# Two-layer transformer encoder with Winograd-form feed-forward and four attention groups

A Trainium2 kernel in Tile, and a series of changes to it. Each change is traced through the code, then its result is given.

Each of two layers runs `ffn`, `mixer` and `ffn` on x, held as four SBUF tiles of 128 tokens. The float32 matmul operands are split into a high and a low part, and in `ffn` TensorE adds three products of these parts. `ffn` forms the gate and up projections for 11 pairs of column blocks by seven block products over the al tiles, keeps the 22 results as H tiles, splits them again in `hparts` and runs the down projection into eight banks. `layer_norm` or `norm_to_al` then updates x, and `to_xT` or `to_al` prepares the operands of the next part. Dependencies between engines are derived from tile accesses; what the code itself settles is the order of the writes and how many slots each tag has.

## The inputs

The reference program's inputs, by name, type and shape:

~~~text
x: float32 [1, 512, 1024]
w_in: float32 [2, 1024, 2208]
win_sink: float32 [2, 4]
mla_q_norm: float32 [2, 256]
mla_w_uq: float32 [2, 256, 384]
mla_kv_norm: float32 [2, 128]
mla_w_ukv: float32 [2, 128, 512]
ax_q_norm: float32 [2, 64]
ax_k_norm: float32 [2, 64]
diff_lambda: float32 [2, 4, 32]
diff_subln: float32 [2, 64]
w_out: float32 [2, 1024, 1024]
ffn_w_gu: float32 [2, 2, 1024, 5632]
ffn_w_down: float32 [2, 2, 2816, 1024]
ln_g: float32 [2, 3, 1024]
ln_b: float32 [2, 3, 1024]
~~~

## The kernel

This version passes the check below. Parts that the changes do not touch are left out, as marked.

~~~python
import collections
import math
from contextlib import ExitStack
import numpy as np
import concourse.bass as bass
import concourse.tile as tile
from concourse import mybir
from concourse._compat import with_exitstack
F32 = mybir.dt.float32
F32R = mybir.dt.float32r
AF = mybir.ActivationFunctionType
ALU = mybir.AluOpType
AX = mybir.AxisListType
PSUM = bass.MemoryType.PSUM
P = 128
DM = 1024
S = 512
NT = S // P
DEPTH = 2
FF = 2816
NC = FF // P
KD = DM // P
ALPHA = (2 * DEPTH) ** 0.25
EPS = 1e-5
A0, B0, C0, D0 = 0, 512, 928, 1440
INV_A = 1.0 / ALPHA
FD = DM // 2
ROPE_SCALE = 96 ** -0.5
def shape_constants():
    f = np.float32
    p = np.arange(P)
    ident = np.eye(P, dtype=f)
    nd_d = -np.abs(p[:, None] + 384 - np.arange(896)[None, :]).astype(f)
    da = np.abs(p[:, None] + 128 - np.arange(384)[None, :])
    nd_a = np.where(da <= 128, -da.astype(np.float64), -1e30).astype(f)
    inv = (10000.0 ** (-np.arange(0, 32, 2, dtype=np.float64).astype(f).astype(np.float64) / 32)).astype(f)
    def cs(pos):
        ang = pos.astype(f)[:, None] * inv[None, :]
        ang = ang.astype(f).astype(np.float64)
        return np.cos(ang).astype(f), np.sin(ang).astype(f)
    pos = np.arange(S)
    cr, sr = cs(pos // 64)
    cc, sc = cs(pos % 64)
    cos_c = np.concatenate([cr, cr, cc, cc], 1)
    sin_c = np.concatenate([-sr, sr, -sc, sc], 1)
    cb, sb = cs(pos)
    cos_b = np.concatenate([cb, cb], 1)
    sin_b = np.concatenate([-sb, sb], 1)
    nat = lambda t: np.ascontiguousarray(t.reshape(NT, P, -1).transpose(1, 0, 2).reshape(P, -1)).astype(f)
    qs = f(ROPE_SCALE)
    cos_bt = np.ascontiguousarray(np.tile((cos_b * qs).T, (4, 1))).astype(f)
    sin_bt = np.ascontiguousarray(np.tile((sin_b * qs).T, (4, 1))).astype(f)
    sc_a = [[0.125 * 2.0 ** (2 * j + pp // 64 + 1) for j in range(2)] for pp in range(P)]
    sc_d = [[32 ** -0.5 * 2.0 ** (4 + 2 * j + pp // 64 + 1) for j in range(2)] for pp in range(P)]
    scales = np.concatenate([np.array(sc_a), np.array(sc_d)], 1).astype(f)
    return {
        "ident": ident, "nd_d": nd_d, "nd_a": nd_a,
        "cos_c": nat(cos_c), "sin_c": nat(sin_c),
        "cos_k": nat(cos_b), "sin_k": nat(sin_b),
        "cos_bt": cos_bt, "sin_bt": sin_bt, "scales": scales,
    }
@with_exitstack
def tile_encoder(ctx: ExitStack, tc: tile.TileContext, d: dict, out: bass.AP):
    nc = tc.nc
    ve, se, ge, te = nc.vector, nc.scalar, nc.gpsimd, nc.tensor
    def pool(name, bufs=1, **kw):
        return ctx.enter_context(tc.tile_pool(name=name, bufs=bufs, **kw))
    cst, st, raw, whi, wlo, blk, sm = (pool("cst"), pool("state"), pool("raw"), pool("whi"), pool("wlo"),
                                       pool("blk"), pool("small"))
    ps = pool("ps", 2, space=PSUM)
    RAW, WB = 3, 4
    BUFS = {"v": 8, "st": 8, "kr": 1, "hl": 10, "nat": 4, "tb": 3, "o": 2, "od": 1, "o2": 2, "p": 6, "oT": 8}
    NPT = 4
    LAG = 3
    BUDGET = {"C": 2.4, "D": 2.95, "A": 2.95, "B": 1.4, None: 2.95}
    HURRY = 30
    NA = 3
    def load(dst, src):
        nc.sync.dma_start(dst, src)
    def block(tag, name, dt=F32, width=512):
        return blk.tile([P, width], dt, tag=tag, name=name, bufs=BUFS[tag])
    BANKS = {"s": 2, "pt": 2, "pj": 3, "pv": 1}
    def bank(tag, name):
        return ps.tile([P, 512], F32, tag=tag, name=name, bufs=BANKS[tag])
    def bank4(tag, name):
        return bank(tag, name).rearrange("p (t c) -> p t c", c=P)
    pe = [0.0]
    def tr(o, a):
        te.transpose(o, a, ident)
        pe[0] += P / 2400.0
    const = {}
    for n in ("ident", "nd_d", "nd_a", "scales"):
        t = cst.tile(list(d[n].shape), F32, name=n)
# ... lines 94 to 96 left out
    mhalf = cst.tile([P, 24], F32, name="mhalf")
    ve.memset(mhalf, -0.5)
    x = [st.tile([P, DM], F32, name=f"x{t}") for t in range(NT)]
    xT = {}
    def new_xT():
        for hl in "hl":
            for g in range(2):
                xT[hl, g] = st.tile([P, 4, 512], F32R, tag="xT", name=f"xT{hl}{g}", bufs=4)
    def xk(hl, k, sl=slice(0, 512)):
        return xT[hl, k // 4][:, k % 4, sl]
    def turned_x(t):
        bs = []
        for g in range(2):
            b = bank4("pt", "xtp")
            for k in range(4):
                tr(b[:, k], x[t][:, (4 * g + k) * P:(4 * g + k + 1) * P])
            bs.append(b)
            yield g, b
    def to_xT(t):
        for g, b in turned_x(t):
            h = xT["h", g][:, :, t * P:(t + 1) * P]
            se.copy(h, b)
            ve.tensor_tensor(xT["l", g][:, :, t * P:(t + 1) * P], b, h.bitcast(F32), op=ALU.subtract)
    al = {}
    kept = {}
    def new_al():
        kept.clear()
        for n in (4, 5, 6, 7):
            t = st.tile([P, 8, 256], F32R, tag="xT", name=f"al{n}", bufs=4)
            al[n] = [(t[:, 0:4], t[:, 4:8], 0, 4)]
        for n, tag in ((1, "st"), (2, "st"), (3, "v")):
            al[n] = []
            for k0 in (0, 2):
                h, l = (block(tag, f"al{n}", F32R).rearrange("p (k c) -> p k c", k=2) for _ in range(2))
                al[n].append((h, l, k0, 2))
    def alk(n, hl, k):
        for h, l, k0, nk in al[n]:
            if k0 <= k < k0 + nk:
                return (h if hl == "h" else l)[:, k - k0]
    def al_split(n, i, src, sign=1.0):
        for h, l, k0, nk in al[n]:
            cs = slice(i * P, (i + 1) * P)
            v = src[:, k0:k0 + nk]
            if sign == 1.0:
                se.copy(h[:, :, cs], v)
                ve.tensor_tensor(l[:, :, cs], v, h[:, :, cs].bitcast(F32), op=ALU.subtract)
            else:
                se.activation(h[:, :, cs], v, AF.Copy, scale=sign)
                ve.scalar_tensor_tensor(l[:, :, cs], v, sign, h[:, :, cs].bitcast(F32), op0=ALU.mult, op1=ALU.subtract)
    def b4(tag, name):
        return block(tag, name).rearrange("p (t c) -> p t c", c=P)
    def to_al(t, gt=None):
        i = t % 2
        def whole(g, b, tag, name):
            o = b4(tag, name)
            if gt is None:
                se.copy(o, b)
                return o, o
            for k in range(4):
                kk = 4 * g + k
                se.activation(o[:, k], b[:, k], AF.Identity, bias=gt[:, 1, kk:kk + 1], scale=gt[:, 0, kk:kk + 1])
            return o, o
        if t < 2:
            for g, b in turned_x(t):
                kept[g, i], b = whole(g, b, "hl", "ac")
                al_split(1 + g, i, b, -1.0)
            return
        turned = list(turned_x(t))
        a22, b1 = whole(*turned[1], "tb", "a22")
        if gt is None:
            b0 = turned[0][1]
            t7 = b4("tb", "t7")
        else:
            t7, b0 = whole(*turned[0], "tb", "t7")
        t5 = b4("tb", "t5")
        ve.tensor_tensor(t5, b0, a22, op=ALU.subtract)
        al_split(5, i, t5)
        ve.tensor_tensor(t7, b0, kept[0, i], op=ALU.subtract)
        t6 = kept[0, i]
        ve.tensor_tensor(t6, t6, t5, op=ALU.subtract)
        al_split(6, i, t6)
        al_split(7, i, t7)
        al_split(4, i, b1, -1.0)
        t3 = kept[1, i]
        ve.tensor_tensor(t3, t3, t6, op=ALU.subtract)
        al_split(3, i, t3)
    def wsplit(r, n, view, lo=None, pieces=1):
        h = whi.tile([P, DM], F32R, tag="h", name="wh", bufs=WB)
        l = wlo.tile([P, DM], F32R, tag="l", name="wl", bufs=WB)
        return split_into(h, l, r, n, view, lo, pieces)
    def split_into(h, l, r, n, view, lo, pieces):
        for i in range(pieces):
            q = slice(i * n // pieces, (i + 1) * n // pieces)
            if 2 * i % pieces == 0:
                w = slice(q.start, q.start + n // min(2, pieces))
                se.copy(h[:, w], r[:, w])
            (lo or ve).tensor_tensor(l[:, q], r[:, q], h[:, q].bitcast(F32), op=ALU.subtract)
        return view(h), view(l)
    def unit_rows(src, lo=None):
        r = raw.tile([P, DM], F32, tag="r", name="wr", bufs=RAW)
        load(r, src)
        return wsplit(r, DM, lambda a: a, lo)
    def unit_cols(srcs, lo=None, pieces=1, early=False):
        r = raw.tile([P, DM], F32, tag="r", name="wr", bufs=RAW)
# ... lines 201 to 207 left out
        if early:
            h, l = (blk.tile([P, DM], F32R, tag="pt", name="we", bufs=NPT) for _ in range(2))
            return split_into(h, l, r, k * n, v, lo, pieces)
        return wsplit(r, k * n, v, lo, pieces)
    def cols_of(w):
        return w.rearrange("(k p) f -> p k f", p=P)
    def mm(o, a, b, start, stop, **kw):
        te.matmul(o, a, b, start=start, stop=stop, **kw)
        n = 1
        for w in b.shape[1:]:
            n *= w
        pe[0] += n / 2400.0
    def proj_t(b, wh, wl, tok=slice(0, S)):
        b = b[:, tok]
        for k in range(KD):
            mm(b, wh[:, k], xk("h", k, tok), k == 0, False)
            mm(b, wh[:, k], xk("l", k, tok), False, False)
        for k in range(KD):
            mm(b, wl[:, k], xk("h", k, tok), False, k == KD - 1)
    def evac_high(b, h, scale=None):
        if scale is None:
            se.copy(h, b)
        else:
            se.activation(h, b, AF.Identity, scale=scale)
    def evac_low(b, h, l, scale=None):
        if scale is None:
            ve.tensor_tensor(l, b, h.bitcast(F32), op=ALU.subtract)
        else:
            ve.scalar_tensor_tensor(l, b, scale, h.bitcast(F32), op0=ALU.mult, op1=ALU.subtract)
    def evac(b, h, l, scale=None):
        evac_high(b, h, scale)
        evac_low(b, h, l, scale)
    def gain_tiles(l, i, tags=("hl",) * 4):
        out_ = []
        for n in range(2):
            for w in ("ln_g", "ln_b"):
                t = block(tags[len(out_)], w)
                load(t, d[w][l, i, n * FD:(n + 1) * FD].partition_broadcast(P))
                out_.append(t)
        return out_
    def layer_norm(t, accs, c, gb, shared=False):
        stt = sm.tile([P, 2, 6], F32, tag="bn", name="bn", bufs=2)
        xs = [x[t][:, n * FD:(n + 1) * FD] for n in range(2)]
        for n in range(2):
            ve.scalar_tensor_tensor(xs[n], accs[n], c * INV_A, xs[n], op0=ALU.mult, op1=ALU.add)
        for n in range(2):
            ve.bn_stats(stt[:, n], xs[n])
        rs, mv = norm_factors(stt)
        both = range(1 if shared else 2)
        for n in both:
            ve.scalar_tensor_tensor(xs[n], xs[n], mv[:, 0:1], gb[2 * n], op0=ALU.subtract, op1=ALU.mult)
        if shared:
            ge.tensor_scalar(rs[:, 0:1], mv[:, 0:1], rs[:, 1:2], -1.0, op0=ALU.mult, op1=ALU.mult)
            se.activation(xs[1], xs[1], AF.Identity, bias=rs[:, 0:1], scale=rs[:, 1:2])
            ge.tensor_tensor(xs[1], xs[1], gb[2], op=ALU.mult)
            ge.tensor_tensor(xs[1], xs[1], gb[3], op=ALU.add)
        for n in both:
            ve.scalar_tensor_tensor(xs[n], xs[n], rs[:, 1:2], gb[2 * n + 1], op0=ALU.mult, op1=ALU.add)
    def norm_factors(stt):
        mv = sm.tile([P, 2], F32, tag="mv", name="mv", bufs=2)
        ve.bn_aggr(mv, stt)
        rs = sm.tile([P, 2], F32, tag="rs", name="rs", bufs=2)
        ve.tensor_scalar(rs[:, 0:1], mv[:, 1:2], 1.0, EPS * INV_A * INV_A, op0=ALU.mult, op1=ALU.add)
        ge.tensor_tensor(rs[:, 1:2], rs[:, 0:1], mhalf[:, 0:1], op=ALU.pow)
        return rs, mv
    gained = []
    def norm_to_al(t, accs, c, l, i):
        if t == 0:
            gt = sm.tile([P, 2, 8], F32, tag="gt", name="gt", bufs=1)
            load(gt, d["ln_t"][l, i])
            gained[:] = [gt]
        stt = sm.tile([P, 2, 6], F32, tag="bn", name="bn", bufs=2)
        xs = [x[t][:, n * FD:(n + 1) * FD] for n in range(2)]
        for n in range(2):
            ve.scalar_tensor_tensor(xs[n], accs[n], c * INV_A, xs[n], op0=ALU.mult, op1=ALU.add)
            ve.bn_stats(stt[:, n], xs[n])
        rs, mv = norm_factors(stt)
        ve.tensor_scalar(rs[:, 0:1], mv[:, 0:1], rs[:, 1:2], -1.0, op0=ALU.mult, op1=ALU.mult)
        for n in range(2):
            se.activation(xs[n], xs[n], AF.Identity, bias=rs[:, 0:1], scale=rs[:, 1:2])
        to_al(t, gained[0])
        if t == NT - 1:
            gained.append(gain_tiles(l, i, ("tb", "tb", "tb", "hl")))
    def gain_later(t):
        for n in range(2):
            xs = x[t][:, n * FD:(n + 1) * FD]
            ve.tensor_tensor(xs, xs, gained[1][2 * n], op=ALU.mult)
            ve.tensor_tensor(xs, xs, gained[1][2 * n + 1], op=ALU.add)
    TAIL = 4
    NB = NC // 2
    HSLOTS = ["oT"] * 8 + ["nat"] * 4 + ["tb"] * 3 + ["hl"] * 6 + ["v"]
    TMP = ["o", "o", "od", "o2", "o2", "kr"]
    def ffn(l, f, last, to_next):
        wgu = cols_of(d["ffn_w_gu"][l, f])
        wd = d["ffn_w_down"][l, f]
        ring = {"raw": 0, "tmp": 0}
        slots = list(HSLOTS)
        H = []
        def raw_tile(name):
            ring["raw"] += 1
            if ring["raw"] % 7 in (1, 3, 5):
                return raw.tile([P, DM], F32, tag="r", name=name, bufs=RAW)
            return blk.tile([P, DM], F32, tag="pt", name=name, bufs=NPT)
        def tmp(name):
            ring["tmp"] += 1
            return block(TMP[ring["tmp"] % len(TMP)], name)
        def parts4(r, early=None):
            if early is None:
                h = whi.tile([P, DM], F32R, tag="h", name="wh", bufs=WB)
                lo = wlo.tile([P, DM], F32R, tag="l", name="wl", bufs=WB)
                pieces = [(h, lo, 0, 4)]
            else:
                pieces = [(block(early, "we", F32R), block(early, "we", F32R), k0, 2) for k0 in (0, 2)]
            out_ = []
            for h, lo, k0, nk in pieces:
                q = slice(k0 * 256, (k0 + nk) * 256)
                se.copy(h, r[:, q])
                ve.tensor_tensor(lo, r[:, q], h.bitcast(F32), op=ALU.subtract)
                out_.append(tuple(w.rearrange("p (k c) -> p k c", c=256) for w in (h, lo)) + (k0, nk))
            return out_
        def product(n, o, w, first):
            for c in range(2):
                seq = []
                for h, lo, k0, nk in w:
                    for k in range(nk):
                        seq += [(h, k, k0 + k, "h"), (h, k, k0 + k, "l")]
                for h, lo, k0, nk in w:
                    for k in range(nk):
                        seq.append((lo, k, k0 + k, "h"))
                for m, (a, k, kk, hl) in enumerate(seq):
                    mm(o[:, c], a[:, k, c * P:(c + 1) * P], alk(n, hl, kk), first and c == 0 and m == 0,
                       c == 1 and m == len(seq) - 1, skip_group_check=True)
        class Pair:
            def __init__(self, j):
                self.j, self.w, self.r = j, {}, {}
            def load(self, gate=True, up=True):
                j = self.j
                for n, k, u in ((11, 0, 0), (21, 1, 0), (12, 0, 1), (22, 1, 1)):
                    if not (up if u else gate):
                        continue
                    self.r[n] = raw_tile(f"b{n}")
                    load(self.r[n].rearrange("p (k c) -> p k c", k=4),
                         wgu[:, 4 * k:4 * k + 4, u * FF + j * 256:u * FF + (j + 1) * 256])
                return self
            def prep12(self, early=(None, None)):
                self.w[1] = parts4(self.r[11], early[0])
                self.w[2] = parts4(self.r[21], early[1])
                return self
            def prep_rest(self):
                r = self.r
                add = lambda o, a, b: ve.tensor_tensor(o, a, b, op=ALU.add)
                add(r[11], r[11], r[12])
                self.w[5] = parts4(r[11])
                t2 = raw_tile("t2")
                add(t2, r[11], r[22])
                self.w[6] = parts4(t2)
                add(r[12], r[12], r[22])
                self.w[7] = parts4(r[12])
                self.w[3] = parts4(r[22])
                add(r[21], r[21], t2)
                self.w[4] = parts4(r[21])
                return self
            def bank(self, tag, name):
                return bank(tag, name).rearrange("p (c t) -> p c t", c=2)
            def run12(self):
                self.a = self.bank("s", "ga")
                product(1, self.a, self.w[1], True)
                self.s1 = tmp("s1").rearrange("p (c t) -> p c t", c=2)
                se.copy(self.s1, self.a)
                b = self.bank("pj", "gb")
                product(2, b, self.w[2], True)
                ve.tensor_tensor(self.s1, b, self.s1, op=ALU.add)
            def run_rest(self):
                v3 = lambda t: t.rearrange("p (c t) -> p c t", c=2)
                a = self.a
                c = self.bank("pj", "gc")
                product(5, c, self.w[5], True)
                p5 = v3(tmp("p5"))
                se.copy(p5, c)
                product(6, a, self.w[6], False)
                u2 = v3(tmp("u2"))
                se.copy(u2, a)
                product(7, a, self.w[7], False)
                ve.tensor_tensor(p5, a, p5, op=ALU.add)
                product(3, c, self.w[3], False)
                se.activation(self.s1, self.s1, AF.Silu, scale=-1.0)
                ve.tensor_tensor(u2, c, u2, op=ALU.add)
                product(4, a, self.w[4], False)
                h0 = v3(block(slots.pop(0), "h0"))
                ve.tensor_tensor(h0, self.s1, u2, op=ALU.mult)
                s2 = v3(tmp("s2"))
                se.activation(s2, a, AF.Silu, scale=-1.0)
                h1 = v3(block(slots.pop(0), "h1"))
                ve.tensor_tensor(h1, s2, p5, op=ALU.mult)
                H.append((h0, h1))
        p0, p1 = Pair(0), Pair(1)
        if opening:
            opening.pop(0)()
            p0.load().prep12(("p", "nat"))
            p0.run12()
            opening.pop(0)()
        else:
            p0.load().prep12(("p", "nat"))
            p0.run12()
        p1.load(up=False).prep12()
        p1.run12()
        if opening:
            opening.pop(0)()
        p0.prep_rest()
        p0.run_rest()
        p1.load(gate=False).prep_rest()
        p1.run_rest()
        for j in range(2, NB):
            p = Pair(j).load().prep12().prep_rest()
            p.run12()
            p.run_rest()
            if gained and j < 6:
                gain_later(j - 2)
            if j == 6:
                gained.clear()
                gb = gain_tiles(l, 2 * f)
        acc = [[bank(tag, f"acc{t}{n}") for n, tag in enumerate(two)]
               for t, two in enumerate((("pt", "pt"), ("pv", "pj"), ("pj", "pj"), ("s", "s")))]
        hparts = {}
        def h_of(c, t):
            j = c // 2
            if j not in hparts:
                tag = ("p", "v")[j % 2] if c < NC - TAIL else "oT"
                hparts[j] = []
                for src in H[j]:
                    hh, hl = (block(tag, n, F32R).rearrange("p (c t) -> p c t", c=2) for n in ("hh", "hl"))
                    se.copy(hh, src)
                    ve.tensor_tensor(hl, src, hh.bitcast(F32), op=ALU.subtract)
                    hparts[j].append((hh, hl))
            return tuple(w[:, c % 2, (t % 2) * P:(t % 2 + 1) * P] for w in hparts[j][t // 2])
        def down(t, c, w, ns=range(2)):
            wh, wl = w
            hh, hl = h_of(c, t)
            for n in ns:
                sl = slice(n * FD, (n + 1) * FD)
                mm(acc[t][n], hh, wh[:, sl], c == 0, False)
                mm(acc[t][n], hl, wh[:, sl], False, False)
                mm(acc[t][n], hh, wl[:, sl], False, c == NC - 1)
        for c in range(NC - TAIL):
            w = unit_rows(wd[c * P:(c + 1) * P])
            for t in range(NT):
                down(t, c, w)
        ws = [unit_rows(wd[c * P:(c + 1) * P]) for c in range(NC - TAIL, NC)]
        if to_next:
            (to_next[0] if len(to_next) > 1 else new_al)()
        for t in range(NT):
            for n in range(2):
                for i in range(TAIL):
                    down(t, NC - TAIL + i, ws[i], (n,))
            if to_next and len(to_next) == 1:
                to_next[0](t, acc[t], 0.5, l, 2 * f)
                continue
            layer_norm(t, acc[t], 0.5, gb, last and t == NT - 2)
            if last:
                for n in range(2 if t == NT - 1 else 1):
                    sl = slice(n * FD, (n + 1) * FD) if t == NT - 1 else slice(0, DM)
                    load(out[0, t * P:(t + 1) * P, sl], x[t][:, sl])
            else:
                to_next[1](t)
    def shifted(dst, src):
        load(dst.bitcast(F32), src.bitcast(F32))
    def v_tiles(tag="v"):
        return [block(tag, f"v{kb}", F32R).rearrange("p (h c) -> p h c", c=P) for kb in range(NT)]
    def v_evac(vt, src, n, dup=1, lo=None):
        s3 = src.rearrange("p (h c) -> p h c", c=64)
        for par in range(2):
# ... lines 479 to 481 left out
            ve.tensor_copy(hs, sv)
            (lo or ge).tensor_tensor(dst[:, :, 64 - 64 * par:128 - 64 * par], sv, hs.bitcast(F32), op=ALU.subtract)
    def settle(tag, o, width):
        c = block(tag, "nat", F32, width)
        se.copy(c, o[:, :width])
        return c
    def stat():
        return sm.tile([P, 4], F32, tag="l4", name="l4", bufs=14)
    def keys_of(i, band):
        return (max(0, i - 1), min(NT, i + 2)) if band else (0, NT)
    def rms_pow(dst, ss, n, k):
        ge.tensor_scalar(dst, ss, 1.0 / n, EPS, op0=ALU.mult, op1=ALU.add)
        ge.tensor_tensor(dst, dst, mhalf[:, :k], op=ALU.pow)
    def up(o, wh, wl, src):
        n = len(src)
        for k in range(n):
            mm(o, wh(k), src[k][0], k == 0, False)
            mm(o, wh(k), src[k][1], False, False)
        for k in range(n):
            mm(o, wl(k), src[k][0], False, k == n - 1)
    class Head:
        def __init__(self, gn, j, par, scores, v_of, slope=None, band=False, sink=None):
            self.gn, self.j, self.par, self.scores, self.v_of = gn, j, par, scores, v_of
            self.slope, self.band, self.sink = slope, band, sink
    class Block:
        def __init__(self, head, i):
            self.h, self.i = head, i
            self.k0, self.k1 = keys_of(i, head.band)
            self.n = (self.k1 - self.k0) * P
    def scores_of(b):
        b.sb = []
        for score in b.h.scores:
            sb = bank("s", "sc")[:, :b.n]
            score(sb, b.i, slice(b.k0 * P, b.k1 * P))
            b.sb.append(sb)
    def max_of(b):
        h, b.l, b.m, b.p = b.h, stat(), stat(), []
        for w, sb in enumerate(b.sb):
            p = block("p", "p")[:, :b.n]
            m = b.m[:, w:w + 1]
            if h.slope is None:
                ve.tensor_reduce(m, sb, AX.X, ALU.max, negate=True)
            else:
                if h.band:
                    o = P if b.i == 0 else 0
                    nd = const["nd_a"][:, o:o + b.n]
                else:
                    nd = const["nd_d"][:, 384 - P * b.i:896 - P * b.i]
                ve.tensor_tensor_reduce(p, sb, nd, -h.slope, h.sink[0] if h.sink else 3.0e38, ALU.add, ALU.min, m)
            b.p.append(p)
    def exp_of(b):
        h = b.h
        for w, (sb, p) in enumerate(zip(b.sb, b.p)):
            src, sign = (sb, 1.0) if h.slope is None else (p, -1.0)
            se.activation(p, src, AF.Exp, bias=b.m[:, w:w + 1], scale=sign, accum_out=b.l[:, w:w + 1])
        if h.sink:
            se.activation(b.l[:, 2:3], b.m[:, 0:1], AF.Exp, bias=h.sink[1], scale=1.0)
    def factors_of(b):
        h, l = b.h, b.l
        if h.sink:
            ve.tensor_tensor(l[:, 0:1], l[:, 0:1], l[:, 2:3], op=ALU.add)
        if len(b.p) == 1:
            ve.reciprocal(l[:, 3:4], l[:, 0:1])
            ge.tensor_scalar(b.p[0], b.p[0], l[:, 3:4], 1.0, op0=ALU.mult, op1=ALU.mult)
        else:
            ve.reciprocal(l[:, 2:3], l[:, 1:2])
            ve.reciprocal(h.r8[:, b.i, h.par:h.par + 1], l[:, 0:1])
            ge.tensor_scalar(l[:, 3:4], l[:, 2:3], l[:, 0:1], h.nlam, op0=ALU.mult, op1=ALU.mult)
    def combine(b):
        ge.tensor_scalar(b.p[1], b.p[1], b.l[:, 3:4], 1.0, op0=ALU.mult, op1=ALU.mult)
        ge.tensor_tensor(b.p[0], b.p[0], b.p[1], op=ALU.add)
    def turn(b):
        h = b.h
        if b.i % 2 == 0:
            h.pts = [blk.tile([P, NT, 256], F32R, tag="pt", name=f"pt{hl}", bufs=NPT) for hl in "hl"]
        b.pts = h.pts
        b.tb = bank4("pt", "ptb")
        for kb in range(b.k0, b.k1):
            tr(b.tb[:, kb], b.p[0][:, (kb - b.k0) * P:(kb - b.k0 + 1) * P])
    def turned_high(b):
        e = b.i % 2
        b.ph, b.pl = (t[:, b.k0:b.k1, e * P:(e + 1) * P] for t in b.pts)
        se.copy(b.ph, b.tb[:, b.k0:b.k1])
    def turned_low(b):
        ve.tensor_tensor(b.pl, b.tb[:, b.k0:b.k1], b.ph.bitcast(F32), op=ALU.subtract)
# ... lines 567 to 581 left out
    def join(h, o2):
        main = slice(64 * h.par, 64 * h.par + 64)
        small = slice(64 - 64 * h.par, 128 - 64 * h.par)
        se.copy(o2[main], h.pv[small])
        ve.tensor_tensor(o2[main], o2[main], h.pv[main], op=ALU.add)
    def mixer(l):
        win = cols_of(d["w_in"][l])
        negsink = sm.tile([P, 4], F32, tag="sink", name="sink", bufs=1)
        nsink = sm.tile([P, 4], F32, tag="nsink", name="nsink", bufs=1)
# ... lines 591 to 598 left out
        le = sm.tile([P, 4], F32, tag="le", name="le", bufs=1)
# ... lines 600 to 605 left out
        gd = sm.tile([P, 2], F32, tag="gd", name="gd", bufs=1)
# ... lines 607 to 634 left out
        EARLY = 4
        raws, parts_of, state = {}, {}, {"load": 0, "split": 0, "free": 0}
        ON_POOL = (5, 6, 7)
        NOW = 9
        side = collections.deque()
        def lo_of(i):
            return ve if i not in ON_POOL else ge
        def sorted_parts(u, h, lo, views, src):
            for a, b_ in views:
                def f(a=a, b_=b_):
                    se.copy(a(h), b_(src))
                    ge.tensor_tensor(a(lo), b_(src), a(h).bitcast(F32), op=ALU.subtract)
                side.append((u, f))
        def split_early(i, r):
            hs, ls = [], []
            for which, keep in ((0, hs), (1, ls)):
                if i < 2:
                    t = blk.tile([P, 2, 512], F32R, tag="pt", name="we", bufs=NPT)
# ... lines 653 to 660 left out
        def split_later(u, r, n, view):
            h = whi.tile([P, DM], F32R, tag="h", name="wh", bufs=WB)
            lo = wlo.tile([P, DM], F32R, tag="l", name="wl", bufs=WB)
# ... lines 664 to 673 left out
        def side_step(n):
            for _ in range(min(n, len(side))):
                side.popleft()[1]()
        def parts(u):
            while any(v == u for v, _ in side):
                side.popleft()[1]()
            return parts_of[u]
        def unit_load():
# ... lines 682 to 684 left out
            r = raw.tile([P, DM], F32, tag="r", name="wr", bufs=RAW)
# ... lines 686 to 702 left out
        def unit_split():
# ... lines 704 to 706 left out
            if u_spec[u][0] == "uq":
                h, lo = (pl.tile([P, DM], F32R, tag=tg, name="wq", bufs=WB).rearrange("p (k n) -> p k n", k=2)
# ... lines 709 to 715 left out
            elif u_spec[u][0] == "ukv":
                h, lo = (pl.tile([P, DM], F32R, tag=tg, name="wk", bufs=WB) for pl, tg in ((whi, "h"), (wlo, "l")))
# ... lines 718 to 729 left out
        def unit_free(n=1):
            state["free"] += n
            fill_units()
# ... lines 733 to 741 left out
        def flush_second():
            while second:
                second.popleft()()
        def take(item=None):
            _, nb, f1, f2 = item or later.popleft()
            if f1:
                f1()
            if f2 or nb:
                second.append(lambda: (f2 and f2(), out_banks.__setitem__(0, out_banks[0] - nb)))
        def flush():
            while later or second:
                while later:
                    take()
                flush_second()
        def defer(f1, f2=None, banks=1):
            later.append((now[0], banks, f1, f2))
# ... lines 758 to 765 left out
        def g_natural(name, width, done, n=2, more=0):
            us = [u for u in order if u[0] == name]
            for t0 in range(0, NT, n):
# ... lines 769 to 784 left out
                for e in range(n):
                    done(t0 + e, bs[e], int(e >= more))
        def g_part(u, scale, to):
            wh, wl = parts(u)
            o = pj("pjt")
# ... lines 790 to 795 left out
            defer_parts(o, scale, lambda v: to.__setitem__(u, v))
        def defer_parts(o, scale, give, tag="hl", banks=1):
            v = []
            def high():
                v.extend(block(tag, "ph", F32R) for _ in range(2))
                evac_high(o, v[0], scale)
            def low():
                evac_low(o, *v, scale)
                give(tuple(v))
# ... lines 805 to 813 left out
        def cost(b):
            return {"C": 2, "D": 2, "A": 2, "B": 3}[b.h.gn] * b.n / 2400.0
        def run(gen):
            for y in gen:
                if y == "sync":
                    flush()
            flush()
        oT, part = {}, {}
        def oT_tiles(gn, j):
            oT[gn, j] = tuple(block("oT", f"oT{gn}{j}{hl}", F32R) for hl in "hl")
            return oT[gn, j]
        def g_out(gns, done=None, ts=range(NT)):
            ks = [(gn, j) for gn in gns for j in range(2)]
            us = [("o" + gn, j) for gn in gns for j in range(2)]
            for t in ts:
                tt = slice(t * P, (t + 1) * P)
                accs = []
                for n in range(2):
                    acc = pj("op")
                    accs.append(acc)
                    sl = slice(n * FD, (n + 1) * FD)
                    for i, (kk, u) in enumerate(zip(ks, us)):
                        wh, wl = parts(u)
                        oh, ol = oT[kk]
                        mm(acc, oh[:, tt], wh[:, sl], i == 0, False)
                        mm(acc, ol[:, tt], wh[:, sl], False, False)
                        mm(acc, oh[:, tt], wl[:, sl], False, i == len(ks) - 1)
                        yield
                    if done is None:
                        defer(None, lambda t=t, sl=sl, acc=acc: add_out(x[t][:, sl], acc))
                if done is not None:
                    defer(None, lambda t=t, accs=accs: done(t, accs), 2)
        def add_out(xs, acc):
            ve.scalar_tensor_tensor(xs, acc, INV_A, xs, op0=ALU.mult, op1=ALU.add)
        def stack_d(h):
# ... lines 849 to 883 left out
        def score_d(h, m):
            def f(sb, i, ks):
                qs, k1 = stack["D", h, m]
                mm(sb, qs[:96, i * P:(i + 1) * P], k1[:96, ks], True, True)
            return f
# ... lines 889 to 893 left out
        gqk = sm.tile([P, 2, 2, 64], F32, tag="gqk", name="gqk", bufs=1)
# ... lines 895 to 911 left out
        ssc = sm.tile([P, NT, 6], F32, tag="ssc", name="ssc", bufs=1)
        def c_done(t, o, nb):
            defer(lambda: c_post(t, o), None, nb)
# ... lines 915 to 928 left out
                    def part(a, w):
                        return a.rearrange("p (h a w c) -> p h a w c", h=6, a=2, w=2)[:, h0:h1, :, w]
# ... lines 931 to 939 left out
        ktab = sm.tile([P, 2, NT, 32], F32, tag="ktab", name="ktab", bufs=1)
# ... lines 941 to 943 left out
        krn = sm.tile([P, NT, 32], F32, tag="krn", name="krn", bufs=1)
        def x_done(t, o, nb):
            defer(lambda: x_post(t, o), None, nb)
        def x_post(t, o):
# ... lines 948 to 950 left out
            tm = sm.tile([P, 32], F32, tag="ktm", name="ktm", bufs=2)
# ... lines 952 to 977 left out
        gb = sm.tile([P, 3], F32, tag="gb", name="gb", bufs=1)
# ... lines 979 to 983 left out
        ssb = sm.tile([P, NT, 2], F32, tag="ssb", name="ssb", bufs=1)
# ... lines 985 to 1002 left out
        def v_a(t):
            va.append(block("v", "va", F32R).rearrange("p (h c) -> p h c", c=P))
            v_evac(va[t], yv[t], 2, dup=2, lo=ve)
        bp = {}
        def v_b(src):
            v = block("v", "vb", F32R).rearrange("p (h c) -> p h c", c=P)
            v_evac(v, src, 4)
            vb.append(v)
# ... lines 1011 to 1032 left out
        def g_one(o, wh, wl, src):
            up(o, lambda k: wh[k], lambda k: wl[k], src)
            yield
# ... lines 1036 to 1042 left out
            def high():
                vq.extend(block("nat", "qn", F32R) for _ in range(2))
                se.activation(vq[0], oq, AF.Copy, scale=ROPE_SCALE)
            def low():
                ve.scalar_tensor_tensor(vq[1], oq, ROPE_SCALE, vq[0].bitcast(F32), op0=ALU.mult, op1=ALU.subtract)
                bp["q", j] = vq
# ... lines 1049 to 1052 left out
        def stack_b(h):
            stack64(("B", h), bp["q", h // 2], (h % 2,), bp["k", h // 2], h % 2)
            qq = block("st", "qq", F32R)
            for ee, a in enumerate((0, 1, 0)):
                shifted(qq[32 * ee:32 * ee + 32], bp["qr"][a][32 * h:32 * h + 32])
            stack["Br", h] = qq
        passed = set()
        def mark(name):
            defer(lambda: None, lambda: passed.add(name), 0)
# ... lines 1062 to 1136 left out
        def at(tick, f):
            events.setdefault(tick, []).append(f)
        def after(mark, f):
            def g(tick):
                reach(tick, mark)
                f()
            return g
# ... lines 1144 to 1152 left out
        def close(h, tick):
# ... lines 1154 to 1164 left out
                def settle_pair(_):
                    h_, l_ = oT_tiles(*key)
                    se.copy(h_, o2)
                    second.append(lambda: ve.tensor_tensor(l_, o2, h_.bitcast(F32), op=ALU.subtract))
# ... lines 1169 to 1171 left out
            def first(_):
                b1 = bank4("pt", "rt1")
                for t in range(NT):
                    tr(b1[:, t], o2[:, t * P:(t + 1) * P])
                on.append(block("od", "don"))
                on.append(on[0].rearrange("p (h c) -> p h c", c=64))
                se.copy(on[0].rearrange("p (t c) -> p t c", c=P), b1)
            def squares(_):
                sq.append(block("o", "dsq"))
                se.activation(sq[0], on[0], AF.Square)
                ssd.extend(sm.tile([P, 8], F32, tag="ssd", name="ssd", bufs=4) for _ in range(2))
                r8 = h.r8.rearrange("p t h -> p (t h)")
                def means():
                    ve.tensor_reduce(ssd[0], sq[0].rearrange("p (h c) -> p h c", c=64), AX.X, ALU.add)
                    ve.tensor_tensor(ssd[1], r8, r8, op=ALU.mult)
                    ve.tensor_tensor(ssd[0], ssd[0], ssd[1], op=ALU.mult)
                    rms_pow(ssd[0], ssd[0], 64, 8)
                second.append(means)
            def scaled(_):
                ve.tensor_tensor(ssd[0], ssd[0], h.r8.rearrange("p t h -> p (t h)"), op=ALU.mult)
                ve.tensor_tensor(on[1], on[1], ssd[0].unsqueeze(2).to_broadcast([P, 8, 64]), op=ALU.mult)
# ... lines 1193 to 1203 left out
        for h in heads:
            if h.gn == "D":
                if h.par == 0:
                    r8s[h.j] = sm.tile([P, NT, 2], F32, tag="r8", name="r8", bufs=2)
                h.r8, h.nlam = r8s[h.j], nlam
        N = len(blocks)
# ... lines 1210 to 1212 left out
        for n in range(N + LAG + 5):
            now[0] = n
            b0, b1, b2, b3, bn = (get(n - k) for k in (0, 1, LAG, LAG + 1, -1))
            if b2:
                turn(b2)
            if b3 and b3.i % 2:
                values(b3)
            items = []
            while later and later[0][0] < n and len(items) < 2:
                items.append(later.popleft())
            two = b0 and len(b0.h.scores) == 2
            if b1 and len(b1.h.scores) == 1:
                factors_of(b1)
            for item in items:
                if not item[2]:
                    take(item)
            flush_second()
            if b0:
                with tc.high_priority(HURRY):
                    max_of(b0)
            if two:
                with tc.high_priority(HURRY):
                    exp_of(b0)
            if b2:
                turned_high(b2)
            if b3 and b3.i == 3:
                close(b3.h, n)
            for item in items:
# ... lines 1241 to 1244 left out
            if two:
                factors_of(b0)
                combine(b0)
            elif b0:
                with tc.high_priority(HURRY):
                    exp_of(b0)
            if b2:
                turned_low(b2)
            flush_second()
            side_step(1)
            target = max(target + BUDGET[b0.h.gn if b0 else None], pe[0])
            advance(n, target - (cost(bn) if bn else 0.0))
            target = min(target, pe[0] + 3.0)
            if bn:
                scores_of(bn)
        assert not events
        now[0] = 10 ** 6
        run(fill)
        assert len(passed) == 6
        new_al()
        def finish(t, accs):
            norm_to_al(t, accs, 1.0, l, 1)
        for gns, ts in (("B", range(NA)), ("AB", range(NA, NT))):
            for y in g_out(gns, finish, ts):
                flush()
        flush()
    def enter(ts):
        for t in ts:
            load(x[t], d["x"][0, t * P:(t + 1) * P])
        for t in ts:
            to_al(t)
    def constants():
        for n in ("nd_d", "nd_a", "scales"):
            load(const[n], d[n])
    new_al()
    opening = [lambda: enter((0, 1)), lambda: enter((2, 3)), constants]
    for l in range(DEPTH):
        ffn(l, 0, False, (new_xT, to_xT))
        mixer(l)
        ffn(l, 1, l == DEPTH - 1, (norm_to_al,) if l < DEPTH - 1 else None)
_INS = ["x", "w_in", "win_sink", "mla_q_norm", "mla_w_uq", "mla_kv_norm", "mla_w_ukv", "ax_q_norm", "ax_k_norm",
        "diff_lambda", "diff_subln", "w_out", "ffn_w_gu", "ffn_w_down", "ln_g", "ln_b"]
def kernel(**inputs):
    import concourse.bacc as _bacc
    from concourse.bass_utils import run_bass_kernel_spmd as _run
    nc = _bacc.Bacc("TRN2", target_bir_lowering=False, num_devices=1, dynamic_dma_scratch_size=256)
    arrays, args = {}, {}
    given = {n: np.ascontiguousarray(inputs[n]) for n in _INS}
    given.update(shape_constants())
    rows = [given[n].reshape(DEPTH, 3, KD, P).transpose(0, 1, 3, 2) for n in ("ln_g", "ln_b")]
    given["ln_t"] = np.ascontiguousarray(np.stack(rows, 3))
    for n, a in given.items():
        arrays[f"in_{n}_dram"] = a
        args[n] = nc.dram_tensor(f"in_{n}_dram", a.shape, mybir.dt.from_np(a.dtype), kind="ExternalInput").ap()
    out = nc.dram_tensor("out_0_dram", (1, S, DM), F32, kind="ExternalOutput").ap()
    with tile.TileContext(nc) as tc:
        tile_encoder(tc, args, out)
    r = _run(nc, [arrays], core_ids=[0])
    return r.results[0]["out_0_dram"]
~~~

## The check

Each version is built for the chip and then run in the instruction-level simulator with its race detector on. The run must end, and the outputs must be finite and agree with the reference within bounds. A version can fail by a data race (a PSUM bank conflict among them), a semaphore race, a deadlock, NaN or inf, wrong values, a read of memory that it has not written, or a refusal by the build. The simulator fills memory that was never written with NaN and refuses most reads of bytes that still belong to an earlier tile. Tile gives a tile its slot at its first write; tiles of one tag take their slots in the order in which the code first writes them, while other ready work may be reordered; a deadlock over slots is found when the kernel is built.

## Change 1, to the kernel above

~~~diff
--- before.py
+++ after.py
@@ -237,11 +237,11 @@
     def evac(b, h, l, scale=None):
         evac_high(b, h, scale)
         evac_low(b, h, l, scale)
-    def gain_tiles(l, i, tags=("hl",) * 4):
+    def gain_tiles(l, i):
         out_ = []
         for n in range(2):
             for w in ("ln_g", "ln_b"):
-                t = block(tags[len(out_)], w)
+                t = block("hl", w)
                 load(t, d[w][l, i, n * FD:(n + 1) * FD].partition_broadcast(P))
                 out_.append(t)
         return out_
@@ -252,7 +252,11 @@
             ve.scalar_tensor_tensor(xs[n], accs[n], c * INV_A, xs[n], op0=ALU.mult, op1=ALU.add)
         for n in range(2):
             ve.bn_stats(stt[:, n], xs[n])
-        rs, mv = norm_factors(stt)
+        mv = sm.tile([P, 2], F32, tag="mv", name="mv", bufs=2)
+        ve.bn_aggr(mv, stt)
+        rs = sm.tile([P, 2], F32, tag="rs", name="rs", bufs=2)
+        ge.tensor_scalar(rs[:, 0:1], mv[:, 1:2], 1.0, EPS * INV_A * INV_A, op0=ALU.mult, op1=ALU.add)
+        ge.tensor_tensor(rs[:, 1:2], rs[:, 0:1], mhalf[:, 0:1], op=ALU.pow)
         both = range(1 if shared else 2)
         for n in both:
             ve.scalar_tensor_tensor(xs[n], xs[n], mv[:, 0:1], gb[2 * n], op0=ALU.subtract, op1=ALU.mult)
@@ -263,36 +267,6 @@
             ge.tensor_tensor(xs[1], xs[1], gb[3], op=ALU.add)
         for n in both:
             ve.scalar_tensor_tensor(xs[n], xs[n], rs[:, 1:2], gb[2 * n + 1], op0=ALU.mult, op1=ALU.add)
-    def norm_factors(stt):
-        mv = sm.tile([P, 2], F32, tag="mv", name="mv", bufs=2)
-        ve.bn_aggr(mv, stt)
-        rs = sm.tile([P, 2], F32, tag="rs", name="rs", bufs=2)
-        ve.tensor_scalar(rs[:, 0:1], mv[:, 1:2], 1.0, EPS * INV_A * INV_A, op0=ALU.mult, op1=ALU.add)
-        ge.tensor_tensor(rs[:, 1:2], rs[:, 0:1], mhalf[:, 0:1], op=ALU.pow)
-        return rs, mv
-    gained = []
-    def norm_to_al(t, accs, c, l, i):
-        if t == 0:
-            gt = sm.tile([P, 2, 8], F32, tag="gt", name="gt", bufs=1)
-            load(gt, d["ln_t"][l, i])
-            gained[:] = [gt]
-        stt = sm.tile([P, 2, 6], F32, tag="bn", name="bn", bufs=2)
-        xs = [x[t][:, n * FD:(n + 1) * FD] for n in range(2)]
-        for n in range(2):
-            ve.scalar_tensor_tensor(xs[n], accs[n], c * INV_A, xs[n], op0=ALU.mult, op1=ALU.add)
-            ve.bn_stats(stt[:, n], xs[n])
-        rs, mv = norm_factors(stt)
-        ve.tensor_scalar(rs[:, 0:1], mv[:, 0:1], rs[:, 1:2], -1.0, op0=ALU.mult, op1=ALU.mult)
-        for n in range(2):
-            se.activation(xs[n], xs[n], AF.Identity, bias=rs[:, 0:1], scale=rs[:, 1:2])
-        to_al(t, gained[0])
-        if t == NT - 1:
-            gained.append(gain_tiles(l, i, ("tb", "tb", "tb", "hl")))
-    def gain_later(t):
-        for n in range(2):
-            xs = x[t][:, n * FD:(n + 1) * FD]
-            ve.tensor_tensor(xs, xs, gained[1][2 * n], op=ALU.mult)
-            ve.tensor_tensor(xs, xs, gained[1][2 * n + 1], op=ALU.add)
     TAIL = 4
     NB = NC // 2
     HSLOTS = ["oT"] * 8 + ["nat"] * 4 + ["tb"] * 3 + ["hl"] * 6 + ["v"]
@@ -357,10 +331,10 @@
                 r = self.r
                 add = lambda o, a, b: ve.tensor_tensor(o, a, b, op=ALU.add)
                 add(r[11], r[11], r[12])
-                self.w[5] = parts4(r[11])
                 t2 = raw_tile("t2")
                 add(t2, r[11], r[22])
                 self.w[6] = parts4(t2)
+                self.w[5] = parts4(r[11])
                 add(r[12], r[12], r[22])
                 self.w[7] = parts4(r[12])
                 self.w[3] = parts4(r[22])
@@ -411,6 +385,7 @@
             p0.run12()
         p1.load(up=False).prep12()
         p1.run12()
+        gb = gain_tiles(l, 2 * f)
         if opening:
             opening.pop(0)()
         p0.prep_rest()
@@ -421,18 +396,13 @@
             p = Pair(j).load().prep12().prep_rest()
             p.run12()
             p.run_rest()
-            if gained and j < 6:
-                gain_later(j - 2)
-            if j == 6:
-                gained.clear()
-                gb = gain_tiles(l, 2 * f)
         acc = [[bank(tag, f"acc{t}{n}") for n, tag in enumerate(two)]
                for t, two in enumerate((("pt", "pt"), ("pv", "pj"), ("pj", "pj"), ("s", "s")))]
         hparts = {}
         def h_of(c, t):
             j = c // 2
             if j not in hparts:
-                tag = ("p", "v")[j % 2] if c < NC - TAIL else "oT"
+                tag = ("v", "p")[j % 2] if c < NC - TAIL else "oT"
                 hparts[j] = []
                 for src in H[j]:
                     hh, hl = (block(tag, n, F32R).rearrange("p (c t) -> p c t", c=2) for n in ("hh", "hl"))
@@ -454,14 +424,11 @@
                 down(t, c, w)
         ws = [unit_rows(wd[c * P:(c + 1) * P]) for c in range(NC - TAIL, NC)]
         if to_next:
-            (to_next[0] if len(to_next) > 1 else new_al)()
+            to_next[0]()
         for t in range(NT):
             for n in range(2):
                 for i in range(TAIL):
                     down(t, NC - TAIL + i, ws[i], (n,))
-            if to_next and len(to_next) == 1:
-                to_next[0](t, acc[t], 0.5, l, 2 * f)
-                continue
             layer_norm(t, acc[t], 0.5, gb, last and t == NT - 2)
             if last:
                 for n in range(2 if t == NT - 1 else 1):
@@ -1261,9 +1228,11 @@
         now[0] = 10 ** 6
         run(fill)
         assert len(passed) == 6
+        lngb = gain_tiles(l, 1)
         new_al()
         def finish(t, accs):
-            norm_to_al(t, accs, 1.0, l, 1)
+            layer_norm(t, accs, 1.0, lngb)
+            to_al(t)
         for gns, ts in (("B", range(NA)), ("AB", range(NA, NT))):
             for y in g_out(gns, finish, ts):
                 flush()
@@ -1281,7 +1250,7 @@
     for l in range(DEPTH):
         ffn(l, 0, False, (new_xT, to_xT))
         mixer(l)
-        ffn(l, 1, l == DEPTH - 1, (norm_to_al,) if l < DEPTH - 1 else None)
+        ffn(l, 1, l == DEPTH - 1, (new_al, to_al) if l < DEPTH - 1 else None)
 _INS = ["x", "w_in", "win_sink", "mla_q_norm", "mla_w_uq", "mla_kv_norm", "mla_w_ukv", "ax_q_norm", "ax_k_norm",
         "diff_lambda", "diff_subln", "w_out", "ffn_w_gu", "ffn_w_down", "ln_g", "ln_b"]
 def kernel(**inputs):
@@ -1291,8 +1260,6 @@
     arrays, args = {}, {}
     given = {n: np.ascontiguousarray(inputs[n]) for n in _INS}
     given.update(shape_constants())
-    rows = [given[n].reshape(DEPTH, 3, KD, P).transpose(0, 1, 3, 2) for n in ("ln_g", "ln_b")]
-    given["ln_t"] = np.ascontiguousarray(np.stack(rows, 3))
     for n, a in given.items():
         arrays[f"in_{n}_dram"] = a
         args[n] = nc.dram_tensor(f"in_{n}_dram", a.shape, mybir.dt.from_np(a.dtype), kind="ExternalInput").ap()
~~~

The change drops the deferred gains of `norm_to_al` for `layer_norm` plus `to_al`, loads `gb` into "hl" after `p1.run12()`, and reorders `w[5]`/`w[6]` and the "p"/"v" tags in `h_of`. Two things are to be checked: whether the ten "hl" slots serve `gb`, `lngb`, "ac" and H in first-write order, and whether the "v" slots serve `hparts`, H and the al[3] tiles.

In "hl", `to_al` writes four "ac" tiles for t < 2, last accessed by the splits in `to_al(3)`. `gb` takes four slots after `p1.run12()` and keeps them until `layer_norm` of t = 3. Entries 15 to 20 of `HSLOTS` give H six, from j = 7 on. The "ac" tiles are dead by then, so 4 + 6 = 10 fills the tag exactly. The tail's `down` for t = 0 makes `hparts` of j = 9 and 10 before the first `layer_norm`, so H is gone and `gb` with new "ac" tiles makes 8. `lngb` with "ac" in `mixer` also makes 8, and `lngb` ends with its `layer_norm` of t = 3, before the next `ffn` loads `gb`.

In "v", al[3] holds four of eight slots until pair 10's `product(3, c, self.w[3], False)`, and the last H entry one. `hparts` of an even j takes four, read before the next even j is split, so 5 are live. New al[3] tiles come in `to_al(2)`, after c = 17.

`r[11]` is not written between its `add` and the later `w[5]` split, and `layer_norm` puts gain and bias into x before `to_al` reads it.

Verdict: it passes the check.

Result: the version passed the check.

## Change 2, on top of change 1

~~~diff
--- before.py
+++ after.py
@@ -145,38 +145,26 @@
                 ve.scalar_tensor_tensor(l[:, :, cs], v, sign, h[:, :, cs].bitcast(F32), op0=ALU.mult, op1=ALU.subtract)
     def b4(tag, name):
         return block(tag, name).rearrange("p (t c) -> p t c", c=P)
-    def to_al(t, gt=None):
+    def to_al(t):
         i = t % 2
-        def whole(g, b, tag, name):
-            o = b4(tag, name)
-            if gt is None:
-                se.copy(o, b)
-                return o, o
-            for k in range(4):
-                kk = 4 * g + k
-                se.activation(o[:, k], b[:, k], AF.Identity, bias=gt[:, 1, kk:kk + 1], scale=gt[:, 0, kk:kk + 1])
-            return o, o
         if t < 2:
             for g, b in turned_x(t):
-                kept[g, i], b = whole(g, b, "hl", "ac")
+                kept[g, i] = b4("hl", "ac")
+                se.copy(kept[g, i], b)
                 al_split(1 + g, i, b, -1.0)
             return
-        turned = list(turned_x(t))
-        a22, b1 = whole(*turned[1], "tb", "a22")
-        if gt is None:
-            b0 = turned[0][1]
-            t7 = b4("tb", "t7")
-        else:
-            t7, b0 = whole(*turned[0], "tb", "t7")
-        t5 = b4("tb", "t5")
+        (_, b0), (_, b1) = list(turned_x(t))
+        a22 = b4("tb", "a22")
+        se.copy(a22, b1)
+        al_split(4, i, b1, -1.0)
+        t5, t7 = b4("tb", "t5"), b4("tb", "t7")
         ve.tensor_tensor(t5, b0, a22, op=ALU.subtract)
+        ve.tensor_tensor(t7, b0, kept[0, i], op=ALU.subtract)
         al_split(5, i, t5)
-        ve.tensor_tensor(t7, b0, kept[0, i], op=ALU.subtract)
         t6 = kept[0, i]
         ve.tensor_tensor(t6, t6, t5, op=ALU.subtract)
+        al_split(7, i, t7)
         al_split(6, i, t6)
-        al_split(7, i, t7)
-        al_split(4, i, b1, -1.0)
         t3 = kept[1, i]
         ve.tensor_tensor(t3, t3, t6, op=ALU.subtract)
         al_split(3, i, t3)
@@ -269,7 +257,7 @@
             ve.scalar_tensor_tensor(xs[n], xs[n], rs[:, 1:2], gb[2 * n + 1], op0=ALU.mult, op1=ALU.add)
     TAIL = 4
     NB = NC // 2
-    HSLOTS = ["oT"] * 8 + ["nat"] * 4 + ["tb"] * 3 + ["hl"] * 6 + ["v"]
+    HSLOTS = (["v"] * 4 + ["nat"] * 4 + ["tb"] * 3 + ["hl"] * 6 + ["p"] * 5)
     TMP = ["o", "o", "od", "o2", "o2", "kr"]
     def ffn(l, f, last, to_next):
         wgu = cols_of(d["ffn_w_gu"][l, f])
@@ -313,12 +301,11 @@
                        c == 1 and m == len(seq) - 1, skip_group_check=True)
         class Pair:
             def __init__(self, j):
-                self.j, self.w, self.r = j, {}, {}
-            def load(self, gate=True, up=True):
+                self.j, self.w = j, {}
+            def load(self):
                 j = self.j
+                self.r = {}
                 for n, k, u in ((11, 0, 0), (21, 1, 0), (12, 0, 1), (22, 1, 1)):
-                    if not (up if u else gate):
-                        continue
                     self.r[n] = raw_tile(f"b{n}")
                     load(self.r[n].rearrange("p (k c) -> p k c", k=4),
                          wgu[:, 4 * k:4 * k + 4, u * FF + j * 256:u * FF + (j + 1) * 256])
@@ -354,13 +341,13 @@
             def run_rest(self):
                 v3 = lambda t: t.rearrange("p (c t) -> p c t", c=2)
                 a = self.a
+                product(6, a, self.w[6], False)
+                u2 = v3(tmp("u2"))
+                se.copy(u2, a)
                 c = self.bank("pj", "gc")
                 product(5, c, self.w[5], True)
                 p5 = v3(tmp("p5"))
                 se.copy(p5, c)
-                product(6, a, self.w[6], False)
-                u2 = v3(tmp("u2"))
-                se.copy(u2, a)
                 product(7, a, self.w[7], False)
                 ve.tensor_tensor(p5, a, p5, op=ALU.add)
                 product(3, c, self.w[3], False)
@@ -383,14 +370,14 @@
         else:
             p0.load().prep12(("p", "nat"))
             p0.run12()
-        p1.load(up=False).prep12()
+        p1.load().prep12()
         p1.run12()
         gb = gain_tiles(l, 2 * f)
         if opening:
             opening.pop(0)()
         p0.prep_rest()
         p0.run_rest()
-        p1.load(gate=False).prep_rest()
+        p1.prep_rest()
         p1.run_rest()
         for j in range(2, NB):
             p = Pair(j).load().prep12().prep_rest()
~~~

The change simplifies and reorders `to_al`, runs `product(6, ...)` before `product(5, ...)`, moves H from "oT" to "v" and "p", and loads all of `p1` at once. Two things are to be checked: whether `t2` of `p0` can get its "pt" slot with `p1`'s four raw tiles ahead of it, and whether `hparts` can get four "p" slots while H holds five.

`raw_tile` sends counts that are 1, 3 or 5 modulo 7 to "r" (3 slots), the others to "pt" (4 slots). `p0` draws 1 to 4: `b11`, `b12` in "r", `b21`, `b22` in "pt". `p1.load()` draws 5 to 8: `b11` in "r", `b21` and `b12` in "pt", then `b22` for a full "r". `t2` of `p0`, count 9, meets a full "pt".

In "pt", `p0`'s `b21` and `b22` are still needed with `t2`. `p1`'s `b12` waits for `add(r[12], r[12], r[22])`, hence for `p1`'s `b22`; `p1`'s `b21` waits for `p1`'s `t2`, count 10, in "r" behind that `b22`. In "r", `p0`'s `b11` waits for `add(t2, r[11], r[22])`, `p0`'s `b12` for the `w[7]` split, whose "h" tile follows that of `parts4(t2)`, and `p1`'s `b11` for `p1`'s `t2`. Nothing is released, and the circle is closed.

H leaves "oT" free, so `hparts` of j = 9 and 10 can empty four of H's five "p" slots early, and the second place holds. The build deadlocks on `t2`.

Verdict: it deadlocks.

Result: the version deadlocked.

~~~text
DeadlockException: Deadlock detected!
Tile t2_372 (needed by I-373, InstTensorTensor from kernel.py::319) is waiting for a slot of tag 'pt' of pool 'blk' (bufs=4); all of that tag's slots are held by b12_295, b21_154, b21_293, b22_158.
Tile b22_297 (needed by I-298, InstDMACopy from kernel.py::79) is waiting for a slot of tag 'r' of pool 'raw' (bufs=3); all of that tag's slots are held by b11_152, b11_291, b12_156.
Tile sink_13857 (needed by I-13859, InstDMACopy from kernel.py::79) is waiting for a slot of tag 'sink' (without tag= or offset=, a tile's tag is its name) of pool 'small' (bufs=1); all of that tag's slots are held by sink_3613.
[cut]
~~~

## Change 3, on top of change 1

~~~diff
--- before.py
+++ after.py
@@ -145,38 +145,26 @@
                 ve.scalar_tensor_tensor(l[:, :, cs], v, sign, h[:, :, cs].bitcast(F32), op0=ALU.mult, op1=ALU.subtract)
     def b4(tag, name):
         return block(tag, name).rearrange("p (t c) -> p t c", c=P)
-    def to_al(t, gt=None):
+    def to_al(t):
         i = t % 2
-        def whole(g, b, tag, name):
-            o = b4(tag, name)
-            if gt is None:
-                se.copy(o, b)
-                return o, o
-            for k in range(4):
-                kk = 4 * g + k
-                se.activation(o[:, k], b[:, k], AF.Identity, bias=gt[:, 1, kk:kk + 1], scale=gt[:, 0, kk:kk + 1])
-            return o, o
         if t < 2:
             for g, b in turned_x(t):
-                kept[g, i], b = whole(g, b, "hl", "ac")
+                kept[g, i] = b4("hl", "ac")
+                se.copy(kept[g, i], b)
                 al_split(1 + g, i, b, -1.0)
             return
-        turned = list(turned_x(t))
-        a22, b1 = whole(*turned[1], "tb", "a22")
-        if gt is None:
-            b0 = turned[0][1]
-            t7 = b4("tb", "t7")
-        else:
-            t7, b0 = whole(*turned[0], "tb", "t7")
-        t5 = b4("tb", "t5")
+        (_, b0), (_, b1) = list(turned_x(t))
+        a22 = b4("tb", "a22")
+        se.copy(a22, b1)
+        al_split(4, i, b1, -1.0)
+        t5, t7 = b4("tb", "t5"), b4("tb", "t7")
         ve.tensor_tensor(t5, b0, a22, op=ALU.subtract)
+        ve.tensor_tensor(t7, b0, kept[0, i], op=ALU.subtract)
         al_split(5, i, t5)
-        ve.tensor_tensor(t7, b0, kept[0, i], op=ALU.subtract)
         t6 = kept[0, i]
         ve.tensor_tensor(t6, t6, t5, op=ALU.subtract)
+        al_split(7, i, t7)
         al_split(6, i, t6)
-        al_split(7, i, t7)
-        al_split(4, i, b1, -1.0)
         t3 = kept[1, i]
         ve.tensor_tensor(t3, t3, t6, op=ALU.subtract)
         al_split(3, i, t3)
@@ -354,13 +342,13 @@
             def run_rest(self):
                 v3 = lambda t: t.rearrange("p (c t) -> p c t", c=2)
                 a = self.a
+                product(6, a, self.w[6], False)
+                u2 = v3(tmp("u2"))
+                se.copy(u2, a)
                 c = self.bank("pj", "gc")
                 product(5, c, self.w[5], True)
                 p5 = v3(tmp("p5"))
                 se.copy(p5, c)
-                product(6, a, self.w[6], False)
-                u2 = v3(tmp("u2"))
-                se.copy(u2, a)
                 product(7, a, self.w[7], False)
                 ve.tensor_tensor(p5, a, p5, op=ALU.add)
                 product(3, c, self.w[3], False)
~~~

The change inlines `whole` in `to_al`, moves its splits of al[4] and al[7] earlier, and runs `product(6, ...)` before `product(5, ...)` in `run_rest`. Two things are to be checked: whether `t7` reads `kept[0, i]` before `t6` overwrites it, and whether `u2` copies bank `a` after products 1 and 6 and before product 7.

For t ≥ 2 the code writes `ve.tensor_tensor(t7, b0, kept[0, i], op=ALU.subtract)`, then `al_split(5, i, t5)`, then `t6 = kept[0, i]` with its in-place subtract. The read stands before the overwrite of the same tile, and the tracked write-after-read dependency keeps that order. `al_split(4, i, b1, -1.0)` reads the bank itself, which holds what `a22` copies, and nothing writes `b1` in between. Each VectorE instruction here takes at most one PSUM input. `a22`, `t5` and `t7` fill the three "tb" slots, and `a22` is released by the subtract into `t5`.

Bank `a` is opened by `product(1, self.a, self.w[1], True)`. `product(6, a, self.w[6], False)` adds to it, `se.copy(u2, a)` reads the sum of products 1 and 6, and `product(7, a, self.w[7], False)` follows, held behind that copy. `product(5, c, self.w[5], True)` in between clears accumulate bits, but the Trainium skill's page "PSUM — Partial Sum Buffer" limits this to the bank it writes, which is `c`. The sums in `u2` and `p5` keep their terms.

Verdict: it passes the check.

Result: the version passed the check.

## Change 4, on top of change 3

~~~diff
--- before.py
+++ after.py
@@ -257,7 +257,7 @@
             ve.scalar_tensor_tensor(xs[n], xs[n], rs[:, 1:2], gb[2 * n + 1], op0=ALU.mult, op1=ALU.add)
     TAIL = 4
     NB = NC // 2
-    HSLOTS = ["oT"] * 8 + ["nat"] * 4 + ["tb"] * 3 + ["hl"] * 6 + ["v"]
+    HSLOTS = (["v"] * 4 + ["nat"] * 4 + ["tb"] * 3 + ["hl"] * 6 + ["p"] * 5)
     TMP = ["o", "o", "od", "o2", "o2", "kr"]
     def ffn(l, f, last, to_next):
         wgu = cols_of(d["ffn_w_gu"][l, f])
~~~

The change rewrites `HSLOTS` so that H takes four "v" and five "p" slots in place of eight "oT" and one "v". Two things are to be checked: whether `hparts` of odd j can get four of the six "p" slots while late H tiles hold five, and whether the eight "v" slots serve the first H tiles, al[3] and `hparts` of even j.

Entries 17 to 21 of `HSLOTS` are "p": `h1` of j = 8 and both tiles of j = 9 and 10. "p" has six slots, so the first tile of `hparts` for j = 1 takes the last one and three more wait. `hparts` for j = 9 and 10 uses "oT", because there c is not below `NC - TAIL`. H no longer takes "oT", so all eight of those slots are free. Its copies and subtracts read finished H tiles and its own high parts, and can run ahead of the waiting ones. They release four "p" tiles; one H tile and four `hparts` tiles make 5 of 6. For its "p" slots, each later odd j needs the matmuls of the odd j before it, which come earlier in the code.

In "v", al[3] holds four slots and H of j = 0 and 1 four, which is 8 of 8. al[3] is last read by pair 10's `product(3, c, self.w[3], False)`, which needs no `hparts`. Then `hparts` for j = 0 takes those four slots, and its splits release H of j = 0. Later even j reuse slots that are released by splits or matmuls earlier in the code.

Verdict: it passes the check.

Result: the version passed the check.

## Change 5, to the kernel above

~~~diff
--- before.py
+++ after.py
@@ -411,6 +411,7 @@
             p0.run12()
         p1.load(up=False).prep12()
         p1.run12()
+        gb = gain_tiles(l, 2 * f)
         if opening:
             opening.pop(0)()
         p0.prep_rest()
@@ -421,11 +422,6 @@
             p = Pair(j).load().prep12().prep_rest()
             p.run12()
             p.run_rest()
-            if gained and j < 6:
-                gain_later(j - 2)
-            if j == 6:
-                gained.clear()
-                gb = gain_tiles(l, 2 * f)
         acc = [[bank(tag, f"acc{t}{n}") for n, tag in enumerate(two)]
                for t, two in enumerate((("pt", "pt"), ("pv", "pj"), ("pj", "pj"), ("s", "s")))]
         hparts = {}
~~~

The change loads `gb` right after `p1.run12()` and removes the calls of `gain_later` and `gained.clear()` from the pair loop. Two things are to be checked: whether the ten "hl" slots serve `gb`, the last tile of `gained[1]` and six H tiles, and whether every `x[t]` left by `norm_to_al` receives its gain and bias before `layer_norm` reads it as the residual.

`gain_tiles(l, i, ("tb", "tb", "tb", "hl"))` puts one tile in "hl", `gb` puts four and `HSLOTS` six, which is 11 for ten slots. The tile of `gained[1]` has no access after its load, though, so its slot is released once the load is done. The "ac" tiles end with `to_al(3)`. `gb` and H then fill the ten slots, and this place holds.

In `norm_to_al`, `se.activation(xs[n], xs[n], AF.Identity, bias=rs[:, 0:1], scale=rs[:, 1:2])` leaves only the normalised value in `x[t]`. `to_al(t, gained[0])` applies `gt` to the transposed copies that feed al, not to `x[t]`. `gain_later` is the only code that multiplies `x[t]` by `gained[1][2 * n]` and adds `gained[1][2 * n + 1]`, and no call of it is left.

The next `ffn` therefore computes its branch from gained al tiles and adds it to `xs[n]` without `ln_g` and `ln_b`. This happens after both mixers and after the second `ffn` of layer 0, so the residual is wrong three times and the output has wrong values.

Verdict: it gives wrong values.

Result: the version gave wrong values.

~~~text
output 0 (1, 512, 1024): relative error 2.000e-01 (under 2e-2 is asked for); farthest at (0, 23, 146): 0.6534342765808105 for -1.7910475730895996
~~~

## Change 6, on top of change 3

~~~diff
--- before.py
+++ after.py
@@ -257,7 +257,7 @@
             ve.scalar_tensor_tensor(xs[n], xs[n], rs[:, 1:2], gb[2 * n + 1], op0=ALU.mult, op1=ALU.add)
     TAIL = 4
     NB = NC // 2
-    HSLOTS = ["oT"] * 8 + ["nat"] * 4 + ["tb"] * 3 + ["hl"] * 6 + ["v"]
+    HSLOTS = (["v"] * 4 + ["nat"] * 4 + ["tb"] * 3 + ["hl"] * 6 + ["p"] * 5)
     TMP = ["o", "o", "od", "o2", "o2", "kr"]
     def ffn(l, f, last, to_next):
         wgu = cols_of(d["ffn_w_gu"][l, f])
@@ -371,14 +371,14 @@
         else:
             p0.load().prep12(("p", "nat"))
             p0.run12()
-        p1.load(up=False).prep12()
+        p1.load().prep12()
         p1.run12()
         gb = gain_tiles(l, 2 * f)
         if opening:
             opening.pop(0)()
         p0.prep_rest()
         p0.run_rest()
-        p1.load(gate=False).prep_rest()
+        p1.prep_rest()
         p1.run_rest()
         for j in range(2, NB):
             p = Pair(j).load().prep12().prep_rest()
~~~

The change moves H from "oT" to "v" and "p" slots in `HSLOTS` and loads all four raw tiles of `p1` before `p0.prep_rest()`. Two things are to be checked: whether `hparts` of odd j can get four "p" slots while H holds five, and whether `t2` of `p0` can get a "pt" slot before any raw tile ahead of it needs `t2` for its release.

H takes five of six "p" slots: `h1` of j = 8 and both tiles of j = 9 and 10. `hparts` for j = 9 and 10 writes "oT", which H no longer uses, so its splits can run early and release four of them. One H tile and four `hparts` tiles make 5, and this place holds.

`raw_tile` gives counts 1, 3 and 5 modulo 7 to "r" (3 slots), the others to "pt" (4). `p0` and `p1` draw eight counts before `t2`. "pt" then holds `b21`, `b22` of `p0` and `b21`, `b12` of `p1`; "r" holds `b11`, `b12` of `p0` and `b11` of `p1`. `p1`'s `b22`, count 8, waits for "r"; `t2` of `p0`, count 9, waits for "pt".

`p0`'s `b11`, `b21` and `b22` are still needed with `t2`. `p0`'s `b12` waits for the `w[7]` split, whose "h" tile follows that of `parts4(t2)`. `p1`'s `b12` needs `p1`'s `b22`; `p1`'s `b11` and `b21` need `p1`'s own `t2`, in "r" behind `b22`. None of these seven slots can be released, so the build deadlocks.

Verdict: it deadlocks.

Result: the version deadlocked.

~~~text
DeadlockException: Deadlock detected!
Tile t2_372 (needed by I-373, InstTensorTensor from kernel.py::320) is waiting for a slot of tag 'pt' of pool 'blk' (bufs=4); all of that tag's slots are held by b12_295, b21_154, b21_293, b22_158.
Tile b22_297 (needed by I-298, InstDMACopy from kernel.py::79) is waiting for a slot of tag 'r' of pool 'raw' (bufs=3); all of that tag's slots are held by b11_152, b11_291, b12_156.
Tile sink_13857 (needed by I-13859, InstDMACopy from kernel.py::79) is waiting for a slot of tag 'sink' (without tag= or offset=, a tile's tag is its name) of pool 'small' (bufs=1); all of that tag's slots are held by sink_3613.
[cut]
~~~
